# A change to a kernel

A Trainium2 kernel in Tile for eight cores. Each change is traced through the code before it is run; then its result is given, and at the end why.

## The inputs

From the reference program:

~~~python
D_MODEL = 1024
BATCH = 1
SEQ = 1024
DEPTH = 2
GRID_W = 64
CTX_LEN = 256
MIX_W = D_MODEL
N_MIXERS = 4
BR_W = MIX_W // N_MIXERS
HEAD_DIM = 64
RET_HEADS = BR_W // HEAD_DIM
SG_HEADS = BR_W // HEAD_DIM
GDN_HEADS = BR_W // HEAD_DIM
RET_CHUNK = 128
SG_CHUNK = 128
GDN_CHUNK = 64
CONV_W = 3
ROPE_BASE = 10000.0
EPS = 1e-6
SEGMENTS = (BR_W,) * 15 + (GDN_HEADS,) * 4
IN_W = 15 * BR_W + 4 * GDN_HEADS
kernel_name = 'hybrid_parallel_mixer_dit_block'
flip_time = functools.partial(jnp.flip, axis=1)
_drawn_inputs = setup_float32
def setup_float32(seed: int = 0) -> dict:
    key = jax.random.key(0)
    ks = jax.random.split(key, 18)
    def nrm(k, shape, s):
        return jax.random.normal(k, shape, jnp.float32) * s
    dt = jnp.exp(jax.random.uniform(ks[16], (DEPTH, 2, GDN_HEADS), jnp.float32,
                                    minval=math.log(1e-3), maxval=math.log(1e-1)))
    return {
        'x': nrm(ks[0], (BATCH, SEQ, D_MODEL), 1.0),
        'c': nrm(ks[1], (BATCH, D_MODEL), 1.0),
        'ctx': nrm(ks[2], (BATCH, CTX_LEN, D_MODEL), 1.0),
        'c_ctx': nrm(ks[3], (D_MODEL,), 1.0),
        'w_mod': nrm(ks[4], (DEPTH, D_MODEL, 3 * D_MODEL), 0.5 * D_MODEL ** -0.5),
        'b_mod': nrm(ks[5], (DEPTH, 3 * D_MODEL), 0.02),
        'g_pre': 1.0 + nrm(ks[6], (DEPTH, D_MODEL), 0.02),
        'g_post': 1.0 + nrm(ks[7], (DEPTH, D_MODEL), 0.02),
        'w_in': nrm(ks[8], (DEPTH, D_MODEL, IN_W), D_MODEL ** -0.5),
        'w_out': nrm(ks[9], (DEPTH, MIX_W, D_MODEL), MIX_W ** -0.5),
        'ret_norm_g': 1.0 + nrm(ks[10], (DEPTH, BR_W), 0.02),
        'sg_w': nrm(ks[11], (DEPTH, SG_HEADS, SG_CHUNK, SG_CHUNK), SG_CHUNK ** -0.5),
        'sg_b': 1.0 + nrm(ks[12], (DEPTH, SG_HEADS, SG_CHUNK), 0.1),
        'sc_conv_w': nrm(ks[13], (DEPTH, CONV_W, BR_W), CONV_W ** -0.5),
        'gdn_conv_w': nrm(ks[14], (DEPTH, CONV_W, 3 * BR_W), CONV_W ** -0.5),
        'gdn_a_log': jnp.log(jax.random.uniform(ks[15], (DEPTH, 2, GDN_HEADS), jnp.float32, minval=1.0, maxval=16.0)),
        'gdn_dt_bias': dt + jnp.log(-jnp.expm1(-dt)),
        'gdn_norm_g': 1.0 + nrm(ks[17], (DEPTH, HEAD_DIM), 0.02),
    }
def setup_float32(seed=0):
    import zlib
    import numpy as np
    out = dict(_drawn_inputs(seed))
    spreads = {}
    factors = {'g_pre': 3.583,
     'g_post': 6.805,
     'ret_norm_g': 8.0,
     'sg_b': 4.108,
     'gdn_a_log': 2.736,
     'gdn_norm_g': 8.0}
    for name, (base, spread) in spreads.items():
        noise = np.random.default_rng([zlib.crc32(name.encode()), seed]).standard_normal(out[name].shape)
        drawn = base * np.exp(spread * noise) if base else spread * noise
        out[name] = __import__('jax').numpy.asarray(drawn.astype(out[name].dtype))
    for name, factor in factors.items():
        out[name] = (out[name] * factor).astype(out[name].dtype)
    return out
def setup_inputs():
    return {k: jnp.asarray(v).astype(jnp.bfloat16) for k, v in setup_float32(0).items()}
~~~

## The kernel

This version passes the check below. Parts that the changes do not touch are left out, as marked.

~~~python
import numpy as np
import ml_dtypes
from concourse.libnrt import PhysicalAddress
from concourse.replica_groups import get_dma_mask_from_physical, logical_to_physical_core_id
from concourse import bass, mybir
ACT = mybir.ActivationFunctionType
OP = mybir.AluOpType
AX = mybir.AxisListType
BF = mybir.dt.bfloat16
F32 = mybir.dt.float32
I32 = mybir.dt.int32
EPS = 1e-6
GROUP = [list(range(8))]
FQ = 388
CH = 10
LVL = (2, 4, 8, 16)
NBC = 13
def input_shard_spec():
    eight = ("core_a", "core_b", "hbm")
    return {
        "w_mod": (None, None, eight),
        "b_mod": (None, eight),
    }
def _tables():
    bf = ml_dtypes.bfloat16
    i = np.arange(128)
    A, B = i[:, None], i[None, :]
# ... lines 28 to 30 left out
    for p in range(8):
# ... lines 32 to 38 left out
        cb[p, :, 4] = np.eye(128)
        lo = lambda s: ((A // (2 * s) == B // (2 * s)) & (A // s % 2 == 1) & (B // s % 2 == 0)).astype(np.float32)
        low = lambda s: lo(s) if d == 0 else lo(s).T
        cb[p, :, 5] = low(1).T
        cb[p, :, 6] = -1.0 * le
# ... lines 44 to 66 left out
    for t in range(2):
        for f in range(128):
            sel[2 * t + f // 64, t, f] = 1
    return cb.astype(bf), cf, sel.astype(bf)
def kernel(tc, ins, outs):
    nc = tc.nc
# ... lines 73 to 82 left out
    with pool_cm as P, wk_cm as W2, psA_cm as PA, psB_cm as PB:
        uid = [0]
        def sb(shape, dt=BF, tag=None, pool=None):
            uid[0] += 1
            n = tag or f"t{uid[0]}"
            return (pool or P).tile(list(shape), dt, name=f"{n}_{uid[0]}", tag=n)
        def psa(shape, dt=F32):
            uid[0] += 1
            return PA.tile(list(shape), dt, name=f"pa{uid[0]}", tag="pa")
        def psb(shape, dt=F32):
            uid[0] += 1
            return PB.tile(list(shape), dt, name=f"pb{uid[0]}", tag="pb")
        tog = [0]
        def evac(o, i):
            tog[0] ^= 1
            if tog[0]:
                nc.vector.tensor_copy(out=o, in_=i)
            else:
                nc.scalar.copy(out=o, in_=i)
        def mm(o, l, r, s, e):
            nc.tensor.matmul(o, lhsT=l, rhs=r, start=s, stop=e, skip_group_check=True)
        V, S, GP = nc.vector, nc.scalar, nc.gpsimd
        def warm(n, rhs):
            ps = psb([128, rhs.shape[-1]])
            for _ in range(n):
                mm(ps[:], ones[:], rhs, True, True)
        def tt(o, a, b, op, eng=None):
            (eng or V).tensor_tensor(out=o, in0=a, in1=b, op=op)
        def rsq(o, i, add):
            sh = list(o.shape)
            it = 3 if sh[1] > 16 else 2
            xx = W2.tile(sh, F32, name=f"rx{uid[0]}", tag=f"rx{sh[1]}", bufs=(1 if sh[1] > 100 else 2))
            t = W2.tile(sh, F32, name=f"rt{uid[0]}", tag=f"rt{sh[1]}", bufs=(1 if sh[1] > 100 else 2))
# ... lines 116 to 127 left out
        def rsqs(o, i, scale, e):
            np_ = list(o.shape)[0]
            S.activation(out=o, in_=i, func=ACT.Sqrt, scale=scale, bias=epst[0:np_, e : e + 1])
            V.reciprocal(out=o, in_=o)
        def hint(func, src):
            dm = sb([1, 1], F32, tag="dm")
            S.copy(out=dm[:], in_=src)
            S.activation(out=dm[:], in_=epst[0:1, 0:1], func=func)
# ... lines 136 to 171 left out
        q.dma_start(out=pv[0:4, :], in_=ins["ret_norm_g"].rearrange("l (a b) -> (l a) b", b=128))
        for j in range(2):
            q.dma_start(out=pv[52:54, j * 64 : j * 64 + 64], in_=ins["gdn_norm_g"][:, :])
        bc = sb([128, 4, 8])
        q.dma_start(
            out=bc[:, 0:2, :],
            in_=ins["gdn_a_log"].rearrange("l d h -> (l d h)").unsqueeze(0).to_broadcast([128, 16]).rearrange("p (l f) -> p l f", l=2),
        )
        q.dma_start(
            out=bc[:, 2:4, :],
            in_=ins["gdn_dt_bias"].rearrange("l d h -> (l d h)").unsqueeze(0).to_broadcast([128, 16]).rearrange("p (l f) -> p l f", l=2),
        )
        sel = sb([4, 2, 128])
        sgb = sb([4, 2, 128])
        wA, wB, wC, wO, sgw = [None] * 2, [None] * 2, [None] * 2, [None] * 2, [None] * 2
        def gate(dst, src):
            S.copy(out=dst, in_=src)
        def load_A(l, g=None, g1=None):
            wA[l] = sb([128, 8, 768], tag="wA")
            if l == 0:
                nc.sync.dma_start(out=wA[l][:, 0:4], in_=win[l][:, 0:4, 0:768])
            if g is not None:
                gate(wA[l][0:1, 4, 0:1], g())
            elif g1 is not None:
                gate(wA[l][0:1, :, :].rearrange("p (a b) f -> p a b f", a=2)[:, :, 0, 0], g1.to_broadcast([1, 2]))
            if l:
                nc.sync.dma_start(out=wA[l][:, 0:4], in_=win[l][:, 0:4, 0:768])
            nc.sync.dma_start(out=wA[l][:, 4:8], in_=win[l][:, 4:8, 0:768])
        def load_B(l):
            wB[l] = sb([128, 8, 784], tag="wB")
            for k in range(0, 8, 2):
                nc.sync.dma_start(out=wB[l][:, k : k + 2, 0:768], in_=win[l][:, k : k + 2, 2816:3584])
            nc.sync.dma_start(out=wB[l][:, :, 768:784], in_=win[l][:, :, 3840:3856])
        CG = ((512, 1280, 512), (0, 768, 512), (2048, 3584, 256), (1024, 1792, 512), (1536, 2304, 512))
        def load_C(l, groups, g=None):
            if 0 in groups:
                wC[l] = sb([128, 8, 2304], tag="wC")
                sgw[l] = sb([128, 4, 128], tag="sgw")
            for n in groups:
                o, c0, w = CG[n]
                if g is not None:
                    gate(wC[l][0:1, 0, o : o + 1], g)
                nc.sync.dma_start(out=wC[l][:, :, o : o + w], in_=win[l][:, :, c0 : c0 + w])
                if n == 0:
                    nc.sync.dma_start(out=sgw[l][:], in_=ins["sg_w"][l].rearrange("h i j -> i h j"))
        def load_O(l, g=None):
            wO[l] = sb([128, 8, 1024], tag="wO")
            if g is not None:
                gate(wO[l][0:1, :, :].rearrange("p (a b) f -> p a b f", a=4)[:, :, 0, 0], g.to_broadcast([1, 4]))
            for k in range(0, 8, 2):
                nc.sync.dma_start(out=wO[l][:, k : k + 2], in_=wov[l][:, k : k + 2])
        ID = cb[:, 4]
        ones = sb([128, 128])
        V.memset(ones[:], 1.0)
        pcT_p = psa([128, 54], BF)
        nc.tensor.transpose(pcT_p[:], pc[:], ID[0:54, 0:54])
        PC = sb([128, 54], F32)
        V.tensor_copy(out=PC[:], in_=pcT_p[:])
        cT = sb([128, 16])
        ct1 = sb([128, 16], F32)
        S.activation(out=ct1[:], in_=PC[:, 0:16], func=ACT.Tanh, scale=0.5)
        V.scalar_tensor_tensor(out=ct1[:], in0=ct1[:], scalar=1.0, in1=PC[:, 0:16], op0=OP.add, op1=OP.mult)
        V.tensor_scalar(out=cT[:], in0=ct1[:], scalar1=0.5, scalar2=None, op0=OP.mult)
        cTv = cT[:].rearrange("p (v k) -> p k v", v=2)
        GS, SH, GG = [None] * 2, [None] * 2, [None] * 2
        mas = [None, None]
        def modulation(l):
            md = psa([128, 3, 2])
            for j in range(3):
                for k in range(8):
                    mm(md[:, j, :], wm[l][:, k, j * 128 : j * 128 + 128], cTv[:, k, :], k == 0, k == 7)
            ms = sb([128, 3, 2], F32)
            tt(ms[:], md[:], PC[:, 16 + 3 * l : 19 + 3 * l].unsqueeze(2).to_broadcast([128, 3, 2]), OP.add)
            ma = sb([128, 8, 6], F32)
            with tc.collective(replica_groups=GROUP, shared_outs=[ma[:]], sems=1) as cc:
                (r,) = cc.sems
                inc = cc.remote_dma_broadcast_einops(ma[:], ms[:].rearrange("p j v -> p (j v)"), remote_sem=r, repeat="R p f -> S p R f")
                cc.wait_inc(r, inc, acquire=[ma[:]])
            mas[l] = ma
            mo = sb([128, 2, 24], F32)
            for v in range(2):
                V.tensor_copy(
                    out=mo[:, v, :].rearrange("p (r j) -> p r j", j=3), in_=ma[:].rearrange("p r (j v) -> p r j v", v=2)[:, :, :, v]
                )
            gs = sb([128, 2, 8], F32)
            gg = sb([128, 2, 8], F32)
            gp = PC[:, 22 + 8 * l : 30 + 8 * l].unsqueeze(1).to_broadcast([128, 2, 8])
            gq = PC[:, 38 + 8 * l : 46 + 8 * l].unsqueeze(1).to_broadcast([128, 2, 8])
            V.tensor_scalar(out=gs[:], in0=mo[:, :, 8:16], scalar1=1.0, scalar2=32.0, op0=OP.add, op1=OP.mult)
            tt(gs[:], gs[:], gp, OP.mult)
            V.tensor_scalar(out=gg[:], in0=mo[:, :, 16:24], scalar1=32.0, scalar2=None, op0=OP.mult)
            tt(gg[:], gg[:], gq, OP.mult)
            GS[l], SH[l], GG[l] = gs, mo, gg
            return ma
        XN = []
        ss0 = sb([128, 2], F32)
        GP.memset(ss0[:], 1.0)
        for n, src in ((128, x_tm), (38, c_tm)):
            jk = sb([n, 1024], tag="PR")
            S.activation(out=jk[:], in_=src[:], func=ACT.Square, accum_out=ss0[0:n, (n < 128) : (n < 128) + 1])
        rs0 = sb([128, 2], F32)
        rsq(rs0[:], ss0[:], 1024.0 * EPS)
        for n, src in ((128, x_tm), (38, c_tm)):
            xs = sb([n, 1024], tag=("VB", "G2")[n < 128])
            V.tensor_scalar(out=xs[:], in0=src[:], scalar1=rs0[0:n, (n < 128) : (n < 128) + 1], scalar2=None, op0=OP.mult)
            XN.append(xs)
        wA[0] = None
        load_A(0, lambda: (modulation(0), mas[0][0:1, 0, 0:1])[1])
        for a in ((0, 512), (640, NBC * 128)):
            nc.sync.dma_start(out=cb[:].rearrange("p a b -> p (a b)")[:, a[0] : a[1]], in_=cbr[:, a[0] : a[1]])
        load_B(0)
        q = nc.sync
        wm[1] = sb([128, 8, 384], tag="QKT")
        nc.sync.dma_start(out=wm[1][:], in_=wmv[1])
        load_C(0, (0, 1))
        xc_tm = sb([128, 256])
        for g in range(4):
            for c in range(2):
                q.dma_start(
                    out=xc_tm[g * 32 + c * 16 : g * 32 + c * 16 + 16, :],
                    in_=cin[bass.ds(pid * 16 + c * 128, 16), g * 256 : g * 256 + 256],
                )
        q.dma_start(out=sel[:].rearrange("p a b -> p (a b)"), in_=sel_d[:, :])
        q.dma_start(out=sgb[:], in_=ins["sg_b"].rearrange("l h i -> h l i"))
        pvT_p = psa([128, 54], BF)
        nc.tensor.transpose(pvT_p[:], pv[:], ID[0:54, 0:54])
        PV = sb([128, 54], F32)
        V.tensor_copy(out=PV[:], in_=pvT_p[:])
        PV1 = sb([128, 54], F32)
        neas = sb([128, 2, 8], F32)
        S.activation(out=neas[:], in_=bc[:, 0:2, :], func=ACT.Exp)
        V.tensor_scalar(out=neas[:], in0=neas[:], scalar1=-1.0, scalar2=None, op0=OP.mult)
        Xf = sb([128, 1024], F32)
        GP.tensor_copy(out=Xf[:], in_=x_tm[:])
        Xcf = sb([128, 256], F32)
        dgv = sb([128, 18, 128])
        dsv = sb([128, 6, 128])
        def diag_g(l, eng):
            for n in range(18):
                (eng or (V, GP)[n % 2]).tensor_scalar(out=dgv[:, n, :], in0=ID, scalar1=(PV1 if l else PV)[:, 16 + 18 * l + n : 17 + 18 * l + n], scalar2=None, op0=OP.mult)
        def diag_s(l, eng, g):
            PS = sb([128, 12], F32, tag="PS")
            gate(PS[0:1, :], g.to_broadcast([1, 12]))
            eng.tensor_copy(out=PS[:], in_=PV[:, 4:16])
            for n in range(6):
                eng.tensor_scalar(out=dsv[:, n, :], in0=ID, scalar1=PS[:, 6 * l + n : 6 * l + n + 1], scalar2=None, op0=OP.mult)
        def gate_rows(l):
            gb = sb([128, 1280], tag="GB")
            g16 = sb([128, 16], tag="g16")
            V.tensor_copy(out=g16[:], in_=GG[l][:].rearrange("p v k -> p (v k)"))
            gt = sb([8, 2, 128], tag="gv0")
            for v in range(2 - l):
                tp = psb([8, 128], BF)
                nc.tensor.transpose(tp[:], g16[:, v * 8 : v * 8 + 8], ID)
                S.copy(out=gt[:, v], in_=tp[:])
            for a in range(2):
                ps = psb([128, 4, 128])
                for k in range(4):
                    mm(ps[:, k], ID[0:8, 4 * a + k : 4 * a + k + 1].to_broadcast([8, 128]), gt[:, 0], True, True)
                S.copy(out=gb[:, a * 512 : a * 512 + 512], in_=ps[:].rearrange("p k f -> p (k f)"))
            if l == 0:
                ps = psb([128, 2, 128])
                for g in range(4):
                    for b in range(2):
                        mm(ps[32 * g : 32 * g + 32, b], ID[0:8, 2 * g + b : 2 * g + b + 1].to_broadcast([8, 32]), gt[:, 1], True, True)
                S.copy(out=gb[:, 1024:1280], in_=ps[:].rearrange("p k f -> p (k f)"))
            return gb
        hE = sb([128, 10, 8, 6])
        GP.memset(hE[:], 0.0)
        Wn = sb([128, CH, 128])
        GP.memset(Wn[:], 0.0)
        S2 = sb([128, CH, 128])
        GP.memset(S2[:], 0.0)
        Sc = sb([128, CH + 1, 64])
# ... lines 346 to 348 left out
        AB = sb([128, 8, FQ])
        OB = sb([128, 8, 128])
        OC = sb([128, 2, 128])
        def layer(l):
# ... lines 353 to 372 left out
            xps = [psa([128, 4, 128], BF) for _ in range(2)]
            xpk = lambda k: xps[k % 2][:, k // 2, :]
            for k in range(8):
                nc.tensor.transpose(xpk(k), xs[:, k * 128 : k * 128 + 128], ID)
# ... lines 377 to 382 left out
            else:
# ... lines 384 to 392 left out
                xqv = xq[:].rearrange("p b (g t) -> p g b t", g=4)
            colv = lambda t, v, n: t[:, v, 0:8].rearrange("p (g b) -> p g b", b=2).unsqueeze(3).to_broadcast([128, 4, 2, n])
            tx = sb([128, 4, 2, 32], F32, tag="X")
            tt(tx[:], xqv, colv(gs, 1, 32), OP.mult)
# ... lines 397 to 421 left out
            if l == 0:
                te = sb([128, 8, 6], F32, tag="te")
                for v, (e0, e1) in enumerate(((0, 2), (2, 6))):
                    ne = e1 - e0
                    bcv = lambda t: t[:, v, 0:8].unsqueeze(2).to_broadcast([128, 8, ne])
                    tt(te[:, :, e0:e1], xq[:, :, 32 + e0 : 32 + e1], bcv(gs), OP.mult)
                    tt(te[:, :, e0:e1], te[:, :, e0:e1], bcv(mo), OP.add)
# ... lines 429 to 441 left out
            else:
                diag_g(0, None)
            hl = lambda k: hT[:, k, 1:129]
            AC = sb([32, 8, FQ], tag="G2")
            yT = sb([128, 8, 160], tag="yT")
# ... lines 447 to 454 left out
            vns = {}
            todo = []
            def pop(n=1):
                for _ in range(n):
                    if todo:
                        todo.pop(0)()
            def proj(c0, done):
                hold = []
                def half_(t):
                    if t == 0:
                        hold.append(psb([128, 2, Wd]))
                    ps = hold[0]
                    for k in range(8):
                        mm(ps[:, t, :], wC[l][:, k, c0 + t * 128 : c0 + t * 128 + 128], hT[:, k, 0:Wd], k == 0, k == 7)
                    if t == 1:
                        done(ps)
                todo.append(lambda: half_(0))
                todo.append(lambda: half_(1))
            def toks(ap):
                return ap[:, :, 1:129], ap[:, :, 130:166].rearrange("p n (c t) -> p n c t", c=2)[:, :, :, 1:17]
            def silu_to(dst):
                return lambda ps: S.activation(out=dst[:, :, 0:Wd], in_=ps[:], func=ACT.Silu)
            gvs = {}
            mv = sb([128, 2, 2], F32, tag="mv")
            GP.memset(mv[:], 0.0)
            def values(n, np_, lh):
                vp = psb([np_, 256])
                for k in range(8):
                    mm(vp[:], lh(k), wC[l][:, k, 512:768], k == 0, k == 7)
                gvs[n] = sb([np_, 256], F32, tag=f"gv{n}")
                S.activation(out=gvs[n][:], in_=vp[:], func=ACT.Gelu_apprx_tanh)
            def values_norm():
                for n, gv in gvs.items():
                    np_ = gv.shape[0]
                    st = sb([np_, 6], F32, tag=f"st{n}")
                    V.bn_stats(out=st[:], in_=gv[:])
                    V.bn_aggr(out=mv[0:np_, n], in_=st[:])
                rsq(mv[:, :, 1], mv[:, :, 1], EPS)
                for n, gv in gvs.items():
                    np_ = gv.shape[0]
                    vn = sb([np_, 256], tag=f"vn{n}")
                    V.tensor_scalar(out=vn[:], in0=gv[:], scalar1=mv[0:np_, n, 0:1], scalar2=mv[0:np_, n, 1:2], op0=OP.subtract, op1=OP.mult)
                    vns[n] = vn
                if not last:
                    vx = sb([128, 2, 256], tag="vx")
                    with tc.collective(replica_groups=GROUP, shared_outs=[vx[:]], sems=1) as cc:
                        (r,) = cc.sems
                        inc = cc.remote_dma_broadcast_einops(vx[:], vns[1][:], remote_sem=r, repeat="R (c p) f -> S (R p) c f", sizes={"c": 2})
                        cc.wait_inc(r, inc, acquire=[vx[:]])
                    vns[2] = vx
            def sg_weights():
                sp = psb([128, 4, 128], BF)
                for h in range(4):
                    nc.tensor.transpose(sp[:, h], sgw[l][:, h], ID)
                S.copy(out=sgT[:], in_=sp[:])
            def sg_tokens():
                gzl, _ = toks(gz[:])
                sp = psb([128, 2, 128])
                for t in range(2):
                    mm(sp[:, t], sel[:, t], sgb[:, l], True, False)
                    for j in range(2):
                        h = 2 * t + j
                        mm(sp[j * 64 : j * 64 + 64, t], vns[0][:, h * 64 : h * 64 + 64], sgT[:, h], False, True)
                tt(yT[:, 2:4, 0:128], sp[:], gzl, OP.mult)
            def sg_context():
                _, gzc = toks(gz[:])
                sgS = sb([128, 4, 16], tag="sgS")
                GP.tensor_copy(out=sgS[:], in_=sgT[:, :, bass.ds(pid * 16, 16)])
                sbS = sb([4, 16], tag="sbS")
                GP.tensor_copy(out=sbS[:], in_=sgb[:, l, bass.ds(pid * 16, 16)])
                sp = psb([128, 2, 2, 16])
                for t in range(2):
                    for c in range(2):
                        mm(sp[:, t, c], sel[:, t], sbS[:], True, False)
                        for j in range(2):
                            h = 2 * t + j
                            mm(sp[j * 64 : j * 64 + 64, t, c], vns[2][:, c, h * 64 : h * 64 + 64], sgS[:, h], False, True)
                for t in range(2):
                    tt(yT[:, 2 + t, 128:160].rearrange("p (c t) -> p c t", c=2), sp[:, t], gzc[:, t], OP.mult)
            def conv():
                bzl, bzc = toks(bz[:])
                cvp = psb([128, 2, 166])
                for t in range(2):
                    for i in range(3):
                        mm(cvp[:, t, 1 : Wd - 1], dsv[:, i * 2 + t, :], ch[:, t, i : i + Wd - 2], i == 0, i == 2)
                tt(yT[:, 4:6, 0:128], cvp[:, :, 1:129], bzl, OP.mult)
                if not last:
                    cvc = cvp[:, :, 130:166].rearrange("p n (c t) -> p n c t", c=2)[:, :, :, 1:17]
                    tt(yT[:, 4:6, 128:160].rearrange("p n (c t) -> p n c t", c=2), cvc, bzc, OP.mult)
            def gz_done(ps):
                silu_to(gz)(ps)
                tt(gz[:, :, 0:Wd], gz[:, :, 0:Wd], gu[:, :, 0:Wd], OP.mult, GP)
            def conv_in():
                proj(1280, lambda ps: S.copy(out=cs[:, :, 0:Wd], in_=ps[:]))
                proj(1536, lambda ps: tt(ch[:, :, 0:Wd], ps[:], cs[:, :, 0:Wd], OP.mult))
            todo.append(lambda: values(0, 128, hl))
            proj(256, lambda ps: S.activation(out=gu[:, :, 0:Wd], in_=ps[:], func=ACT.Gelu_apprx_tanh))
            if last:
                conv_in()
            else:
                todo.append(lambda: values(1, 32, lambda k: hx[:, k]))
            before = len(todo)
            todo.append(values_norm)
            proj(0, silu_to(z4[:, 0:2]))
            proj(2048, silu_to(z4[:, 2:4]))
            proj(768, gz_done)
            todo.append(sg_weights)
            todo.append(sg_tokens)
            if not last:
                conv_in()
            proj(1792, silu_to(bz))
            proj(1024, lambda ps: tt(bz[:, :, 0:Wd], ps[:], bz[:, :, 0:Wd], OP.mult))
            todo.append(conv)
            rq = psa([128, 512])
            for k in range(8):
                mm(rq[:], hl(k), wA[l][:, k, 0:512], k == 0, k == 7)
            rv = psa([128, 256])
            for k in range(8):
                mm(rv[:], hl(k), wA[l][:, k, 512:768], k == 0, k == 7)
            rqv = rq[:].rearrange("p (g f) -> p g f", f=64)
            ra = sb([128, 8, 64], F32, tag="PR")
            rb = sb([128, 8, 64], F32, tag="PG")
            tt(ra[:], rqv, cf[:, 0:64].unsqueeze(1).to_broadcast([128, 8, 64]), OP.mult)
            rq4 = rq[:].rearrange("p (g a b f) -> p g a b f", a=2, b=2, f=16)
            rb4 = rb[:].rearrange("p g (a b f) -> p g a b f", a=2, b=2)
            sn = cf[:, 64:128].rearrange("p (a b f) -> p a b f", a=2, b=2)
            for b in range(2):
                tt(
                    rb4[:, :, :, b, :],
                    rq4[:, :, :, 1 - b, :],
                    sn[:, :, b, :].unsqueeze(1).to_broadcast([128, 8, 2, 16]),
                    OP.mult,
                )
            for a in range(2):
                tt(
                    AB[:, 0:4, a * 128 : a * 128 + 64],
                    ra[:, a * 4 : a * 4 + 4, :],
                    rb[:, a * 4 : a * 4 + 4, :],
                    OP.add,
                )
            vm = sb([128, 2, 4], F32, tag="vm")
            def center(dst, src, n, np_):
                v4 = src.rearrange("p (h f) -> p h f", f=64)
                V.tensor_reduce(out=vm[0:np_, n], in_=v4, axis=AX.X, op=OP.add)
                V.tensor_scalar(out=vm[0:np_, n], in0=vm[0:np_, n], scalar1=-1.0 / 64, scalar2=None, op0=OP.mult)
                tt(dst[:, 0:4, 256:320], v4, vm[0:np_, n].unsqueeze(2).to_broadcast([np_, 4, 64]), OP.add)
            half = lambda t, a, b, m: t[:, :, 0:384].rearrange("p s (q m f) -> p s q m f", q=3, m=2)[:, a:b, :, m, :]
            center(AB, rv[:], 0, 128)
            V.tensor_copy(out=half(AB, 4, 8, 0), in_=half(AB, 0, 4, 0))
            xa = sb([128, 2, 8], F32, tag="xa")
            GP.memset(xa[:], 0.0)
            th = sb([128, 2, 8], F32, tag="th")
            GP.memset(th[:], 0.0)
            gh = sb([128, 2, 8, 4], tag="gh")
            for n, (np_, lh) in enumerate(((128, hl), (32, lambda k: hx[:, k]))):
                ap = psa([np_, 16])
                for k in range(8):
                    mm(ap[:], lh(k), wB[l][:, k, 768:784], k == 0, k == 7)
                tt(xa[0:np_, n], ap[:, 0:8], bc[0:np_, 2 + l, :], OP.add)
                S.activation(out=th[0:np_, n], in_=ap[:, 8:16], func=ACT.Tanh, scale=0.5)
            nx = sb([128, 2, 8], F32, tag="nx")
            V.scalar_tensor_tensor(out=nx[:], in0=xa[:], scalar=-1.0, in1=xa[:], op0=OP.mult, op1=OP.min)
            S.activation(out=nx[:], in_=nx[:], func=ACT.Exp)
            S.activation(out=nx[:], in_=nx[:], func=ACT.Ln, bias=1.0)
            V.tensor_scalar(out=th[:], in0=th[:], scalar1=0.5, scalar2=0.5, op0=OP.mult, op1=OP.add)
            V.tensor_copy(out=gh[:, :, :, 2], in_=th[:])
            tt(gh[:, :, :, 3], th[:], gh[:, :, :, 2], OP.subtract)
            V.scalar_tensor_tensor(out=xa[:], in0=xa[:], scalar=0.0, in1=nx[:], op0=OP.max, op1=OP.add)
            tt(xa[:], xa[:], nea.unsqueeze(1).to_broadcast([128, 2, 8]), OP.mult)
# ... lines 624 to 633 left out
            def gproj(g):
                gp_ = psa([128, 2, 166])
                for t in range(2):
                    for k in range(8):
                        mm(gp_[:, t, :], wB[l][:, k, (g * 2 + t) * 128 : (g * 2 + t) * 128 + 128], hT[:, k, :], k == 0, k == 7)
                evac(pg[:, g * 2 : g * 2 + 2, :], gp_[:])
            def gconv(g):
                cp = psa([128, 2, 164])
                for t in range(2):
                    for i in range(3):
                        mm(cp[:, t, :], dgv[:, i * 6 + g * 2 + t, :], pg[:, g * 2 + t, i : i + 164], i == 0, i == 2)
                th = sb([128, 2, 164], F32, tag="X")
                S.activation(out=th[:], in_=cp[:], func=ACT.Tanh, scale=0.5)
                V.scalar_tensor_tensor(out=sg6[:, g * 2 : g * 2 + 2, 0:164], in0=th[:], scalar=1.0, in1=cp[:], op0=OP.add, op1=OP.mult)
                GP.tensor_copy(
                    out=sgc[:, g * 2 : g * 2 + 2].rearrange("p g (c t) -> p g c t", c=2),
                    in_=sg6[:, g * 2 : g * 2 + 2, 130:166].rearrange("p g (c t) -> p g c t", c=2)[:, :, :, 0:16],
                )
            def gtok(g, n):
                np_, dst = ((128, AB), (32, AC))[n]
                if n not in tms:
                    tms[n] = psa([np_, 768], BF)
                tm = tms[n]
                for t in range(2 * g, 2 * g + 2):
                    src = sg6[:, t, 0:128] if n == 0 else sgc[:, t, :]
                    nc.tensor.transpose(tm[:, t * 128 : t * 128 + 128], src, ID)
                if g < 2:
                    s2 = sb([np_, 4, 64], F32, tag=("LT", "o21")[n])
                    S.activation(out=s2[:].rearrange("p a b -> p (a b)"), in_=tm[:, g * 256 : g * 256 + 256], func=ACT.Square)
                    V.tensor_reduce(out=ss[0:np_, n, g * 4 : g * 4 + 4], in_=s2[:], axis=AX.X, op=OP.add)
                else:
                    for d2 in range(2):
                        S.mul(out=dst[:, 4 * d2 : 4 * d2 + 4, 320:384], in_=tm[:, 512:768].rearrange("p (h f) -> p h f", f=64), mul=0.5)
            cq = psa([32, 512])
            for k in range(8):
                mm(cq[:], hx[:, k], wA[l][:, k, 0:512], k == 0, k == 7)
            for a in range(2):
                S.copy(out=AC[:, 0:4, a * 128 : a * 128 + 64], in_=cq[:, a * 256 : a * 256 + 256].rearrange("p (h f) -> p h f", f=64))
            gproj(0)
            gproj(1)
            gconv(0)
            gproj(2)
            gconv(1)
            gtok(0, 0)
            gtok(0, 1)
            gconv(2)
            gtok(1, 0)
            gtok(1, 1)
            cv = psa([32, 256])
            for k in range(8):
                mm(cv[:], hx[:, k], wA[l][:, k, 512:768], k == 0, k == 7)
            center(AC, cv[:], 1, 32)
            V.tensor_copy(out=half(AC, 4, 8, 0), in_=half(AC, 0, 4, 0))
            gtok(2, 0)
            gtok(2, 1)
            hint(ACT.Sqrt, ss[0:1, 1, 4:5])
            rs_ = sb([128, 16], F32, tag="l2r")
            rsqs(rs_[:], ss[:].rearrange("p n h -> p (n h)"), 1.0, 2)
            rsv = rs_[:].rearrange("p (n h) -> p n h", n=2)
            V.tensor_scalar(out=rsv[:, :, 0:4], in0=rsv[:, :, 0:4], scalar1=0.125, scalar2=None, op0=OP.mult)
            for n, (np_, dst) in enumerate(((128, AB), (32, AC))):
                tm = tms[n]
                for a in range(2):
                    tt(
                        dst[:, 0:4, a * 128 + 64 : a * 128 + 128],
                        tm[:, a * 256 : a * 256 + 256].rearrange("p (h f) -> p h f", f=64),
                        rsv[0:np_, n, a * 4 : a * 4 + 4].unsqueeze(2).to_broadcast([np_, 4, 64]),
                        OP.mult,
                    )
                    (V, GP)[a if n == 0 else 1 - a].tensor_copy(out=half(dst, 4, 8, 1)[:, :, a], in_=half(dst, 0, 4, 1)[:, :, a])
            RB = sb([128, CH, FQ], tag="RB")
            with tc.collective(replica_groups=GROUP, shared_outs=[RB[:]], sems=2) as cc:
                r1, r2 = cc.sems
                i1 = cc.remote_dma_broadcast_einops(RB[:, 2:10], AB[:], remote_sem=r1, rearrange="R p S f -> S p R f")
                i2 = cc.remote_dma_broadcast_einops(
                    RB[:, 0:2], AC[:], remote_sem=r2, rearrange="R (c p) S f -> S (R p) c f", sizes={"c": 2}
                )
                cc.wait_inc(r1, i1, acquire=[RB[:, 2:10]])
                cc.wait_inc(r2, i2, acquire=[RB[:, 0:2]])
            if l == 0:
                modulation(1)
            gb = gate_rows(l)
            pop(before)
            hint(ACT.Exp, gu[0:1, 0, 0:1])
            if l == 0:
                load_C(0, (2, 3, 4), RB[0:1, 2, 0:1])
            load_O(l, RB[0:1, 2, 0:1])
            if l == 0:
                load_A(1, None, RB[0:1, 2, 0:1])
                load_B(1)
            ghl = sb([128, 2, CH], tag="ghl")
            V.tensor_copy(out=ghl[:], in_=RB[:, :, 384:386].rearrange("p c n -> p n c"))
            nbe = sb([128, CH], F32, tag="nbe")
            V.scalar_tensor_tensor(out=nbe[:], in0=RB[:, :, 386], scalar=-1.0, in1=RB[:, :, 387], op0=OP.mult, op1=OP.subtract)
            be_ = sb([128, CH], F32, tag="be")
            V.tensor_scalar(out=be_[:], in0=nbe[:], scalar1=-1.0, scalar2=None, op0=OP.mult)
            bcol = lambda a: a.unsqueeze(2).to_broadcast([128, CH, 64])
            KB = sb([128, CH, 64], tag="KB")
            tt(KB[:], RB[:, :, 192:256], bcol(nbe[:]), OP.mult)
            batches = [(0, 4), (4, 7), (7, 10)]
            QKT = sb([128, CH, 3, 128], tag="QKT")
            def rb_transposes(n):
                for a, b in ((0, 5), (5, 10)):
                    tp = psa([128, b - a, 128], BF)
                    for c in range(a, b):
                        nc.tensor.transpose(tp[:, c - a, :], RB[:, c, n * 128 : n * 128 + 128], ID)
                    evac(QKT[:, a:b, n], tp[:])
            rb_transposes(1)
            cp = psa([128, 3, CH])
            for n, lh in enumerate((cb[:, 0], cb[:, 1], ones[:])):
                for q in range(2):
                    mm(cp[:, n, :], lh, ghl[:, q], q == 0, q == 1)
            eg = sb([128, 3, CH], F32, tag="eg")
            S.activation(out=eg[:], in_=cp[:], func=ACT.Exp)
            ET = sb([128, CH, 128], tag="ET")
            UI, NUI = cb[:, 0], cb[:, 6]
            def decay(a, b):
                nb = b - a
                pe = psa([128, nb, 128])
                mm(pe[:], ID, cb[:, 3].unsqueeze(1).to_broadcast([128, nb, 128]), True, False)
                for q in range(2):
                    mm(pe[:], NUI, ghl[:, q, a:b].unsqueeze(2).to_broadcast([128, nb, 128]), False, False)
                for c in range(a, b):
                    for q in range(2):
                        mm(pe[:, c - a], ghl[:, q, c : c + 1].to_broadcast([128, 128]), UI, False, q == 1)
                S.activation(out=ET[:, a:b], in_=pe[:], func=ACT.Exp)
            decay(*batches[0])
            KBT = sb([128, CH, 128], tag="E")
            for a, b in ((0, 5), (5, 10)):
                tp = psa([128, b - a, 128], BF)
                for c in range(a, b):
                    nc.tensor.transpose(tp[64:128, c - a, :], KB[:, c, :], ID)
                evac(KBT[64:128, a:b], tp[64:128])
            decay(*batches[1])
            decay(*batches[2])
            hint(ACT.Silu, ET[0:1, CH - 1, 0:1])
            V.tensor_copy(out=cC[64:128, :], in_=eg[64:128, 2, :])
            bg = sb([128, CH], F32, tag="bg")
            tt(bg[:], nbe[:], eg[:, 0], OP.mult)
            QS = sb([128, CH, 128], tag="QS")
            KT = sb([128, CH, 128], tag="KT")
            VB = sb([128, CH, 128], tag="VB")
            LT = sb([128, CH, 128], tag="LT")
            L = sb([128, CH, 128], tag="L")
            LM = sb([128, 4, CH, 128], tag="LM")
            X = sb([128, CH, 128], tag="X")
            XTt = sb([128, CH, 128], tag="XTt")
            PR = sb([128, CH, 128], tag="PR")
            PG = sb([128, CH, 128], tag="PG")
            kg = lambda c: QKT[64:128, c, 1, :]
            bcm = lambda m, nb: cb[:, m].unsqueeze(1).to_broadcast([128, nb, 128])
            for a, b in batches:
                nb = b - a
                sl = slice(a, b)
                kk = psa([128, nb, 128])
                for c in range(a, b):
                    mm(kk[:, c - a], kg(c), KBT[64:128, c, :], True, True)
                tt(LT[:, sl], kk[:], ET[:, sl], OP.mult)
                tt(XTt[:, sl], LT[:, sl], bcm(5, nb), OP.mult)
                tt(XTt[:, sl], XTt[:, sl], bcm(4, nb), OP.add)
                for n in range(4):
                    tt(LM[:, n, sl], LT[:, sl], bcm(7 + n, nb), OP.mult, V if n < 2 else GP)
            tt(VB[:, :, 0:64], RB[:, :, 320:384], bcol(be_[:]), OP.mult, GP)
            tt(VB[:, :, 64:128], RB[:, :, 192:256], bcol(bg[:]), OP.mult, GP)
            tt(KT[:, :, 64:128], RB[:, :, 192:256], bcol(eg[:, 1]), OP.mult, GP)
            tt(QS[:, :, 64:128], RB[:, :, 64:128], bcol(eg[:, 0]), OP.mult, GP)
            V.tensor_scalar(out=KT[:, :, 0:64], in0=RB[:, :, 128:192], scalar1=cf[:, 128:129], scalar2=None, op0=OP.mult)
            V.tensor_scalar(out=QS[:, :, 0:64], in0=RB[:, :, 0:64], scalar1=cf[:, 129:130], scalar2=None, op0=OP.mult)
            if l == 0:
                gate(PV1[0:1, 0:1], LM[0:1, 3, CH - 1, 0:1])
                V.tensor_copy(out=PV1[:], in_=PV[:])
                diag_g(1, GP)
            diag_s(l, GP, LM[0:1, 3, CH - 1, 0:1])
            pop(1)
            for a, b in batches:
                lp = psa([128, b - a, 128], BF)
                for c in range(a, b):
                    nc.tensor.transpose(lp[:, c - a], XTt[:, c], ID)
                S.copy(out=X[:, a:b], in_=lp[:])
            pop(1)
            U = sb([128, CH, 128], tag="E")
            for n in range(4):
                for a, b in batches:
                    nb = b - a
                    sl = slice(a, b)
                    pu = psa([128, nb, 128])
                    for c in range(a, b):
                        mm(pu[:, c - a], LM[:, n, c], X[:, c], True, True)
                    tt(U[:, sl], pu[:], bcm(4, nb), OP.add)
                if n == 1:
                    for a, b in batches:
                        lp = psa([128, b - a, 128], BF)
                        for c in range(a, b):
                            nc.tensor.transpose(lp[:, c - a], LT[:, c], ID)
                        evac(L[:, a:b], lp[:])
                elif n == 2:
                    rb_transposes(0)
                else:
                    pop(1)
                for a, b in batches:
                    nb = b - a
                    sl = slice(a, b)
                    if n < 3:
                        px = psa([128, nb, 128])
                        for c in range(a, b):
                            mm(px[:, c - a], XTt[:, c], U[:, c], True, True)
                        S.copy(out=X[:, sl], in_=px[:])
                    px = psa([128, nb, 128])
                    for c in range(a, b):
                        mm(px[:, c - a], U[:, c], XTt[:, c], True, True)
                    if a == 0:
                        V.tensor_copy(out=XTt[:, sl], in_=px[:])
                    else:
                        S.copy(out=XTt[:, sl], in_=px[:])
            s0 = sb([128, CH, 128], tag="E")
            NN = sb([128, CH, 128], tag="LM")
            UW = sb([128, CH, 128], tag="LO")
            for a, b in batches:
                nb = b - a
                sl = slice(a, b)
                ps = psa([128, nb, 128])
                for c in range(a, b):
                    mm(ps[:, c - a], XTt[:, c], VB[:, c], True, True)
                S.copy(out=s0[:, sl], in_=ps[:])
                ps = psa([128, nb, 128])
                for c in range(a, b):
                    mm(ps[:, c - a], L[:, c], XTt[:, c], True, True)
                tt(NN[:, sl], ps[:], bcm(11, nb), OP.mult)
            def pairs(w, a, b):
                nb = b - a
                sl = slice(a, b)
                p = psa([128, nb, 128])
                r0 = 64 * w
                for c in range(a, b):
                    mm(p[:, c - a], QKT[r0 : r0 + 64, c, 1, :], QKT[r0 : r0 + 64, c, 0, :], True, True)
                if w == 0:
                    tt(PR[:, sl], p[:], bcm(12, nb), OP.mult)
                else:
                    tt(PG[:, sl], p[:], ET[:, sl], OP.mult)
            for it in range(3):
                for a, b in batches:
                    sl = slice(a, b)
                    src = s0 if it == 0 else UW
                    ps = psa([128, b - a, 128])
                    pe_add = b == CH
                    if pe_add:
                        mm(ps[:], ID, s0[:, sl], True, False)
                    for c in range(a, b):
                        mm(ps[:, c - a], NN[:, c], src[:, c], not pe_add, True)
                    if pe_add:
                        S.copy(out=UW[:, sl], in_=ps[:])
                    else:
                        tt(UW[:, sl], ps[:], s0[:, sl], OP.add)
                if it < 2:
                    pop(1)
            for a, b in ((0, 5), (5, 10)):
                ps = psa([128, b - a, 64])
                for c in range(a, b):
                    mm(ps[64:128, c - a, :], UW[:, c, 64:128], KT[:, c, 64:128], True, True)
                S.copy(out=Wn[64:128, a:b, 64:128], in_=ps[64:128])
            BB = sb([128, CH, 64], tag="BB")
            for a, b in ((0, 5), (5, 10)):
                ps = psa([128, b - a, 64])
                for c in range(a, b):
# ... lines 898 to 902 left out
            def reads(a, b):
                ps = psa([128, b - a, 128])
                for c in range(a, b):
                    mm(ps[:, c - a, :], QS[:, c, :], ID, True, False)
                    mm(ps[64:128, c - a, :], UW[:, c, 64:128], PG[:, c], False, True)
                S.copy(out=QKT[:, a:b, 2, :], in_=ps[:])
            side = [lambda: pairs(0, *batches[0]), lambda: reads(*batches[0]), lambda: pairs(0, *batches[1]), lambda: reads(*batches[1])]
            side += [lambda: pairs(0, *batches[2]), lambda: reads(*batches[2])]
            d = pid // 4
            for n in range(CH):
# ... lines 913 to 936 left out
            OL = sb([128, 8, 128], tag="OL")
            OX = sb([32, 8, 128], tag="OX")
# ... lines 939 to 996 left out
                wx = sb([128, 2, 7, 512], tag="wC")
# ... lines 998 to 1017 left out
            if last:
                return fin, allo
            finish(1, 32, OX)
            sl = slice(1024, 1280)
# ... lines 1022 to 1032 left out
            V.scalar_tensor_tensor(out=Xcf[:], in0=og[:, sl], scalar=rpc[:, 0:1], in1=xc_tm[:], op0=OP.mult, op1=OP.add)
            return None
        with tc.manual_schedule(engines={mybir.EngineType.PE}):
            layer(0)
# ... lines 1037 to 1069 left out
~~~

## The check

Each version is built for the chip and then run in the instruction-level simulator with its race detector on. The run must end, and the outputs must be finite and agree with the reference within bounds. A version can fail by a data race, a semaphore race, a deadlock, NaN or inf, wrong values, a read of memory that it has not written, or a refusal by the build. The simulator fills memory that was never written with NaN and refuses most reads of bytes that still belong to an earlier tile. Tile gives a tile its slot at its first write; tiles of one tag take their slots in the order in which the code first writes them, while other ready work may be reordered; a deadlock over slots is found when the kernel is built.

## Change 1, to the kernel above

~~~diff
--- before.py
+++ after.py
@@ -235,13 +235,15 @@
         cTv = cT[:].rearrange("p (v k) -> p k v", v=2)
         GS, SH, GG = [None] * 2, [None] * 2, [None] * 2
         mas = [None, None]
-        def modulation(l):
+        def mod_columns(l):
             md = psa([128, 3, 2])
             for j in range(3):
                 for k in range(8):
                     mm(md[:, j, :], wm[l][:, k, j * 128 : j * 128 + 128], cTv[:, k, :], k == 0, k == 7)
             ms = sb([128, 3, 2], F32)
             tt(ms[:], md[:], PC[:, 16 + 3 * l : 19 + 3 * l].unsqueeze(2).to_broadcast([128, 3, 2]), OP.add)
+            return ms
+        def modulation(l, ms):
             ma = sb([128, 8, 6], F32)
             with tc.collective(replica_groups=GROUP, shared_outs=[ma[:]], sems=1) as cc:
                 (r,) = cc.sems
@@ -276,7 +278,7 @@
             V.tensor_scalar(out=xs[:], in0=src[:], scalar1=rs0[0:n, (n < 128) : (n < 128) + 1], scalar2=None, op0=OP.mult)
             XN.append(xs)
         wA[0] = None
-        load_A(0, lambda: (modulation(0), mas[0][0:1, 0, 0:1])[1])
+        load_A(0, lambda: (modulation(0, mod_columns(0)), mas[0][0:1, 0, 0:1])[1])
         for a in ((0, 512), (640, NBC * 128)):
             nc.sync.dma_start(out=cb[:].rearrange("p a b -> p (a b)")[:, a[0] : a[1]], in_=cbr[:, a[0] : a[1]])
         load_B(0)
@@ -554,7 +556,6 @@
             else:
                 todo.append(lambda: values(1, 32, lambda k: hx[:, k]))
             before = len(todo)
-            todo.append(values_norm)
             proj(0, silu_to(z4[:, 0:2]))
             proj(2048, silu_to(z4[:, 2:4]))
             proj(768, gz_done)
@@ -711,7 +712,7 @@
                 cc.wait_inc(r1, i1, acquire=[RB[:, 2:10]])
                 cc.wait_inc(r2, i2, acquire=[RB[:, 0:2]])
             if l == 0:
-                modulation(1)
+                ms1 = mod_columns(1)
             gb = gate_rows(l)
             pop(before)
             hint(ACT.Exp, gu[0:1, 0, 0:1])
@@ -826,8 +827,11 @@
                         for c in range(a, b):
                             nc.tensor.transpose(lp[:, c - a], LT[:, c], ID)
                         evac(L[:, a:b], lp[:])
+                    values_norm()
                 elif n == 2:
                     rb_transposes(0)
+                    if l == 0:
+                        modulation(1, ms1)
                 else:
                     pop(1)
                 for a, b in batches:
~~~

### Trace

1. Hunks in diff order.
   - `modulation(l)` is split. `mod_columns(l)` keeps `md` (tag pa), 24 matmuls and `ms`; `modulation(l, ms)` keeps `ma`, the collective, and `mo`, `gs`, `gg`.
   - The `load_A(0, ...)` lambda calls both halves.
   - `todo.append(values_norm)` goes.
   - After the RB collective only `ms1 = mod_columns(1)` remains.
   - At n == 1, after the `L` evacuations, `values_norm()` is called. At n == 2, after `rb_transposes(0)`, `modulation(1, ms1)` is called when l == 0.

2. Layer-0 call. `modulation(0, mod_columns(0))` evaluates its argument first, then the body, then `mas[0][0:1, 0, 0:1]` is read. The instruction sequence equals the old one, and `mas[l] = ma` precedes the read. `ms` reaches the broadcast as a parameter of shape [128,3,2]. Nothing changes here.

3. Could `wm[1]` be overwritten before it is read? It has `tag="QKT"`, and `QKT` takes that tag later, first written by `rb_transposes(1)`. `mod_columns(1)` still stands before that and holds every read of `wm[1]`. Only `ms1` crosses the gap. Its `sb([128, 3, 2], F32)` has no tag, so the tag is `t{uid}`, shared with nobody. Its bytes, written by the VectorE add from `md`, survive to n == 2. The pa slot of `md` is freed by that add, as before.

4. Is anything from `modulation(1)` read between the old and new places? `gate_rows(l)` uses `GG[l]`, with l = 0, written by `modulation(0)`. `load_A(1, None, RB...)` gates on RB, not `mas[1]`. The printed uses of `gs` and `mo` in layer 0 come earlier and belong to index 0. Layer 1 is traced after layer 0, hence after n == 2. `ms1` is bound only under l == 0 and read only under l == 0.

5. Queue count by hand. Layer 0: `values(0)`, two halves of `proj(256)`, `values(1)`, so `before` = 4. Last layer: 1 + 2 + 4 = 7. Both are counted above the removed line, so `pop(before)` still runs all `values` calls; `gvs[0]` and, in layer 0, `gvs[1]` exist.

6. Does a consumer of `vns` now run before `values_norm`? Remaining queue up to `sg_tokens`: `proj(0)` two, `proj(2048)` two, `proj(768)` two, `sg_weights`, `sg_tokens`. The pops before the n == 1 call are after `diag_s`, after the X transposes, and n = 0: three items, the third being half 0 of `proj(2048)`. `sg_tokens` is eighth. Later printed pops are n = 3 and it = 0, 1, reaching six. So `vns[0]` is set first. `sg_context` reads `vns[2]`; its call is unprinted, but its operands follow the projections, which finish after n == 1.

7. Does shifting each entry one pop earlier break a pb tile? In the printed pops the new pairs are h0,h1 | h0 at n=0, h1 at n=3 | h0 at it=0, h1 at it=1. No printed psb allocation falls between the halves. `gz_done` now runs at it = 1 and reads `gu`, finished in `pop(before)`. Pops in the left-out scan lines shift too; `if todo` covers a shorter list.

8. Name and shape check in `values_norm`: its loop variable `n` is local to the function, so the outer `n == 1` is undamaged. `mv` was zeroed by GP memset; in the last layer column 1 stays zero and `rsq` adds EPS (partly left out). Tags `st`, `vn`, `vx`, `rx2`, `rt2` match no printed temporary of the solve, so no slot cycle arises there.

9. Collective order becomes RB, vx, ma instead of RB, ma, vx. Can two cores disagree and block? All cores run one program; each collective has its own `sems=1` and its own `wait_inc(..., acquire=...)`. `vx` is written only in layer 0 and `ma` is untagged, so no earlier tenant exists for a remote write to hit. Sources `vns[1]` (32 partitions) and `ms1` are written before sending. No PE instruction lies inside either call, and no PE instruction uses their results until `sg_tokens` or later.

10. Engines: `bn_stats` on VectorE reads SBUF `gv`; no PSUM operand reaches GpSimd, which the Trainium skill's PSUM page forbids. No new operand is introduced.

11. Weighing: the riskiest new access is the late broadcast of `ms1` after `QKT` has taken over the slot of `wm[1]`; `mod_columns(1)` staying before `rb_transposes(1)` closes it. The shifted pops in unprinted lines leave small doubt. The forecast is a pass.

Verdict before the run: it passes the check (chance of passing: 87 in 100).

### Result

The version passed the check.

## Why change 1 passed

A near version deadlocked:

~~~text
concourse.bass_interp.DeadlockException: Deadlock detected!
Tile wC_268_1619 (needed by I-1621, InstDMACopy from kernel.py::214) is waiting for a slot of tag 'wC' of pool 'sb' (bufs=1); all of that tag's slots are held by wC_33_240.
Tile sgw_269_1620 (needed by I-1622, InstDMACopy from kernel.py::216) is waiting for a slot of tag 'sgw' of pool 'sb' (bufs=1); all of that tag's slots are held by sgw_34_241.
Tile QKT_126_714 (needed by I-721, InstTensorCopy from kernel.py::101) is waiting for a slot of tag 'QKT' of pool 'sb' (bufs=1); all of that tag's slots are held by QKT_32_238.
[cut]
~~~

From that version to this one:

~~~diff
--- before.py
+++ after.py
@@ -236,5 +236,5 @@
         GS, SH, GG = [None] * 2, [None] * 2, [None] * 2
         mas = [None, None]
-        def modulation(l):
+        def mod_columns(l):
             md = psa([128, 3, 2])
             for j in range(3):
@@ -243,4 +243,6 @@
             ms = sb([128, 3, 2], F32)
             tt(ms[:], md[:], PC[:, 16 + 3 * l : 19 + 3 * l].unsqueeze(2).to_broadcast([128, 3, 2]), OP.add)
+            return ms
+        def modulation(l, ms):
             ma = sb([128, 8, 6], F32)
             with tc.collective(replica_groups=GROUP, shared_outs=[ma[:]], sems=1) as cc:
@@ -277,5 +279,5 @@
             XN.append(xs)
         wA[0] = None
-        load_A(0, lambda: (modulation(0), mas[0][0:1, 0, 0:1])[1])
+        load_A(0, lambda: (modulation(0, mod_columns(0)), mas[0][0:1, 0, 0:1])[1])
         for a in ((0, 512), (640, NBC * 128)):
             nc.sync.dma_start(out=cb[:].rearrange("p a b -> p (a b)")[:, a[0] : a[1]], in_=cbr[:, a[0] : a[1]])
@@ -710,4 +712,6 @@
                 cc.wait_inc(r1, i1, acquire=[RB[:, 2:10]])
                 cc.wait_inc(r2, i2, acquire=[RB[:, 0:2]])
+            if l == 0:
+                ms1 = mod_columns(1)
             gb = gate_rows(l)
             pop(before)
@@ -828,5 +832,5 @@
                     rb_transposes(0)
                     if l == 0:
-                        modulation(1)
+                        modulation(1, ms1)
                 else:
                     pop(1)
~~~

The risky place is the slot of tag `QKT`. `wm[1] = sb([128, 8, 384], tag="QKT")` holds it until its last read, the matmuls on `wm[l][:, k, j * 128 : ...]`. `QKT = sb([128, CH, 3, 128], tag="QKT")` needs the same slot at its first write, an `evac` in `rb_transposes(1)`.

In this version `ms1 = mod_columns(1)` stands before `gate_rows`, so those matmuls precede `rb_transposes(1)`, and only the untagged `ms` crosses to n == 2.

The near version called the whole `modulation(1)` after `rb_transposes(0)`. Its matmuls then stood behind PE work that reads `QKT`, such as `kg(c)` in the `kk` loop, inside `manual_schedule` for PE. The `QKT` write waited for the slot of `wm[1]`, and the readers of `wm[1]` waited behind that write's readers. The message prints this: `QKT_126_714`, needed by InstTensorCopy I-721, waits while all slots are held by `QKT_32_238`. That is `wm[1]`: its number 32 stands directly before the 33 and 34 of `wC_33_240` and `sgw_34_241`, the tiles of `load_C(0, (0, 1))`, which follows it in the code. The `wC` and `sgw` lines are likely consequences: later loads wait for layer 0's tiles, whose remaining readers are stuck behind the same point.

The moved `values_norm` is common to both versions; it runs at n == 1, before `sg_tokens` reads `vns[0]`. The deciding rule, one slot per tag taken at first write, comes from the stated check and the message.

On a chip. No chip run of this version is shown, and a pass in the simulator leaves that open.

The trace in hindsight. The forecast was right. Step 3 decided it: it names the shared tag, the first write in `rb_transposes(1)` and the reads of `wm[1]` kept before it.

Two counts were checked again. Step 6 says "six" for the later printed pops "reaching" point; three items before, then n = 3 and it = 0, 1, make six, so that count holds. Step 7 says "No printed psb allocation falls between the halves", which also holds: the `sg_weights` and `sg_tokens` tiles come later in the queue, and the solve uses `psa`. Step 9 contains a slip: it gives each of the three collectives `sems=1`, but the RB collective has `sems=2` and two `wait_inc` calls; only the two moved ones have `sems=1`. Its conclusion stands.

Steps 6, 7 and 8 leaned on left-out lines (the scan's pops, the call of `sg_context`, `rsq`). The pass settles the doubt about shifted pops for the simulator only.

To carry over. When a producer is moved later past the first write of a tile that shares a bufs=1 tag with its input, check that every read of the old tile still precedes, in the manually scheduled engine's order, that write's readers (and the write itself, if that engine makes it).
